# A change to a kernel

A Trainium2 kernel in raw Bass. Each change is traced through the code before it is run; then its result is given, and at the end why.

## The inputs

From the reference program:

~~~python
D_MODEL = 2048
BATCH = 1
SEQ = 256
DEPTH = 1
MIX_WIDTH = D_MODEL
POOL_WIDTH = MIX_WIDTH // 2
RWKV_WIDTH = MIX_WIDTH - POOL_WIDTH
POOL_WINDOWS = (2, 4, 8, 16)
N_POOL_GROUPS = len(POOL_WINDOWS)
POOL_GROUP = POOL_WIDTH // N_POOL_GROUPS
HEAD_SIZE = 64
N_RWKV_HEADS = RWKV_WIDTH // HEAD_SIZE
D_DECAY_LORA = 64
D_AAA_LORA = 64
D_MV_LORA = 32
D_GATE_LORA = 160
D_FF = 4 * D_MODEL
D_PLE = 256
NORM_EPS = 1e-6
GN_EPS = 64e-5
SHIFT_WIDTH = 3 * RWKV_WIDTH + D_DECAY_LORA + D_AAA_LORA + D_GATE_LORA
IN_WIDTH = POOL_WIDTH + SHIFT_WIDTH
GLA_HEADS = 4
GLA_DK = D_MODEL // 16
GLA_DV = D_MODEL // 8
GLA_GATE_RANK = 16
GLA_GATE_TAU = 16.0
GLA_CHUNK = 64
CONV_WIDTH = 4
NSA_HEADS = 8
NSA_KV_HEADS = 2
NSA_GROUP = NSA_HEADS // NSA_KV_HEADS
NSA_HEAD_DIM = 128
CMP_BLOCK = 32
CMP_STRIDE = 16
CMP_HIDDEN = 128
SEL_BLOCK = 64
SEL_TOPK = 16
WINDOW = 512
Q_BLOCK = 128
D_FF_2 = -(-8 * D_MODEL // (3 * 256)) * 256
EPS = 1e-6
NEG = -1e30
GLA_QK = GLA_HEADS * GLA_DK
def setup_inputs(seed=0):
    out = dict(first_inputs(seed))
    for name, value in second_inputs(seed + 1).items():
        if name != "x":
            out[name + "_2"] = value
    return out
def setup_inputs(seed=0):
    import zlib
    import numpy as np
    out = dict(_drawn_inputs(seed))
    spreads = {}
    factors = {'attn_norm': 3.089,
     'k_k': 6.054,
     'gn_g': 6.863,
     'gn_b': 6.575,
     'mlp_norm': 2.685,
     'ple_norm': 174.383,
     'attn_norm_g_2': 4.241,
     'gla_gate_w2_2': 3.24,
     'gla_gate_b_2': 64.0,
     'gla_norm_g_2': 6.719,
     'nsa_q_norm_g_2': 8.0,
     'nsa_kc_norm_g_2': 200.0,
     'nsa_ks_norm_g_2': 26.646,
     'nsa_kw_norm_g_2': 23.585,
     'cmp_k_pos_2': 8.0,
     'cmp_v_pos_2': 22.983,
     'ffn_norm_g_2': 12.669}
    for name, (base, spread) in spreads.items():
        noise = np.random.default_rng([zlib.crc32(name.encode()), seed]).standard_normal(out[name].shape)
        drawn = base * np.exp(spread * noise) if base else spread * noise
        out[name] = __import__('jax').numpy.asarray(drawn.astype(out[name].dtype))
    for name, factor in factors.items():
        out[name] = (out[name] * factor).astype(out[name].dtype)
    return out
~~~

## The kernel

This version passes the check below. Parts that the changes do not touch are left out, as marked.

~~~python
from contextlib import ExitStack
import numpy as np
import concourse.bass as bass
from concourse import mybir
F32 = mybir.dt.float32
ALU = mybir.AluOpType
ACT = mybir.ActivationFunctionType
AX = mybir.AxisListType.X
P = 128
T = 256
TT = T // P
D = 2048
KT = D // P
CW = 512
# ... lines 15 to 17 left out
RW = 1024
HM = RW // P
C = 64
NCH = T // C
KAPPA = float(np.exp(-0.5))
GN_EPS = 64e-5
LEVELS = (2, 4, 8, 16, 32)
# ... lines 25 to 93 left out
def build(nc, inp, consts, out):
# ... lines 95 to 105 left out
        if ap.tensor.name == "arena":
# ... lines 107 to 114 left out
    ring = sbuf("ring", [P, 2, KT * CW], *((2048 * j, 2048) for j in range(8)))
# ... lines 116 to 128 left out
    arena = sbuf("arena", [P, NA], *R32_AT)
    PS = ctx.enter_context(nc.psum_tensor("PS", [P, 8, 512], F32))
    S = {n: ctx.enter_context(nc.semaphore(n)) for n in SIGNALS.split()}
    def con(name):
        at, n = CONST_AT[name]
        return cst[:, at:at + n]
# ... lines 135 to 144 left out
    def area(at, *dims):
        n = int(np.prod(dims))
        assert at + n <= NA, (at, dims)
        return split(arena[:, at:at + n], dims)
    def over(ap, n):
        return ap.unsqueeze(1).broadcast_to([ap.shape[0], n, ap.shape[1]])
    def along(ap, n):
        return ap.unsqueeze(len(ap.shape)).broadcast_to(list(ap.shape) + [n])
    ident, tri, eye64 = con("ident"), con("tri"), con("eye64")
# ... lines 154 to 160 left out
    def unit_at(s, j):
        return ring[:, s, 2048 * j:2048 * (j + 1)]
    def half_at(s, q):
        return ring[:, s, 1024 * q:1024 * (q + 1)]
    def slot(s):
        return ring[:, s, :].rearrange("p (k n) -> p k n", k=KT)
    LO, HI = slice(0, C), slice(C, P)
    HALF = [LO, HI]
    ss, ms, sq, rs = (small[:, 2 * i:2 * i + 2] for i in range(4))
    gnm, gnv, gns = (small[:, 8 + 16 * i:24 + 16 * i] for i in range(3))
    ZW = T + 1
    Z = area(0, 27, ZW)
    zr, zk, zv = (Z[:, 8 * i:8 * i + 8, 1:ZW] for i in range(3))
    B = 27 * ZW
    tmp1, tmp2, lw, ga, kk = (area(B + 2048 * i, HM, T) for i in range(5))
    AR_AT = B + 5 * 2048
    AR = area(AR_AT, HM, NCH, P)
    BK = area(AR_AT + 4096, HM, NCH, P)
    SD_AT = AR_AT + 8192
    PEND = area(SD_AT + 512, HM, NCH)
    ZSB = area(SD_AT + 544, HM, C)
    prow = area(AR_AT + 4096, 2, P)
    G = area(B, HM, 2, NCH, P)
    DTi = area(AR_AT + 4096, HM, NCH, C)
    Di = area(AR_AT + 6144, HM, NCH, C)
    Fi = area(B + 4 * 2048, HM, NCH, C)
    UVa = [area(AR_AT + 6144, 2, HM, 2, C), area(B + 4 * 2048, 2, HM, 2, C)]
    def UV(c):
        return UVa[c // 2][:, c % 2]
    xflat = xs[:, :, :].rearrange("p a b -> p (a b)")
    HIW1 = [area(Z_AT, 2048), xflat[:, RW:RW + 2048]]
# ... lines 192 to 195 left out
    def BKtok(c):
        v = area(8 * ZW + c * 1024, 1024) if c < 2 else xflat[:, 0:RW]
        return v.rearrange("p (m j) -> p m j", m=HM)
    bonus = zr
    Ytok = area(16 * ZW, TT, RW)
    waup = xflat[:, 0:RW]
    PW = T + 16
    ZP = xflat[:, RW:RW + HM * PW].rearrange("p (m t) -> p m t", m=HM)
    PB = [xflat[:, RW + HM * PW + i * PW:RW + HM * PW + (i + 1) * PW] for i in range(2)]
    SD = [area(SD_AT, HM, C), area(16 * ZW + RW, HM, C)]
    DIF = area(AR_AT + 4096, HM, T)
    GT = area(B + 2048, HM, T)
    XN1 = area(AR_AT, TT, D)
    n1_diagonal = XN1[:, 1, 0:TT * P].rearrange("p (t j) -> p t j", t=TT)
    chunk_sums = small[:, 56:64].rearrange("p (t c) -> p t c", t=TT)
    gain4 = small[:, 64:80]
    scaled_sums = small[:, 80:88].rearrange("p (t c) -> p t c", t=TT)
    rs_fin, rs_n4, rs_sq, rs_gate, rs_n5, scaled_ss = (small[:, 88 + 2 * i:90 + 2 * i] for i in range(6))
# ... lines 214 to 216 left out
    RB = con("levels")[:, 0:T]
    frow = area(25088, P)[0:16]
    poolw = ring[:, 1, 0:2048].rearrange("p (q n) -> p q n", q=8)
    gup, gup2 = ring[:, 1, 2048:3072], ring[0:32, 1, 3072:4096]
# ... lines 221 to 235 left out
    VTOK = area(0, TT, RW)
# ... lines 237 to 239 left out
    OT = area(GC + 4096, TT, RW)
# ... lines 241 to 257 left out
    GDEC = small[:, 8:8 + GH * NCH].rearrange("p (h c) -> p h c", h=GH)
# ... lines 259 to 281 left out
    N_WAG, N_KRV, N_POOL, N_SMALL, N_OUT, N_F1, N_GATE = 0, 1, 7, 9, 10, 14, 46
# ... lines 283 to 287 left out
    UNITS = {4: (0, 1, 2, 3), 3: (0, 1, 2), 2: (0, 2)}
# ... lines 289 to 302 left out
    SUM = {"out": 4, "ffn1": 8, "gate": 24, "first2": 28, "out2": 32, "ffn2": 36, "end": 52}
# ... lines 304 to 310 left out
    def _(sp):
# ... lines 312 to 363 left out
        sp.dma_start(waup[LO], W["w_up"]).then_inc(S["waup_loaded"], 16)
# ... lines 365 to 376 left out
        sp.wait_ge(S["s_ready"], NCH - 1)
# ... lines 378 to 410 left out
        for g in range(4):
            sp.wait_ge(S["sum_step"], SUM["end"] - 3 + g)
# ... lines 413 to 415 left out
    def _(pe):
# ... lines 417 to 428 left out
        def three(dst, weights, tokens, first, last, early=False):
# ... lines 430 to 452 left out
        def turn(p, c):
            pe.wait_ge(S["sum_step"], CLOSES[p] + c + 1)
# ... lines 455 to 502 left out
        pe.wait_ge(S["z_copied"], 1)
# ... lines 504 to 507 left out
        def split_kr(n):
            pe.wait_ge(S["z_copied"], n)
# ... lines 510 to 521 left out
        def krv(n):
            loaded(n)
            pe.wait_ge(S["z_copied"], n)
# ... lines 525 to 533 left out
        heads(lambda m: waup[LO, m * P:(m + 1) * P], lambda m: Z[LO, 24, 1:ZW])
# ... lines 535 to 537 left out
        heads(lambda m: con("headones"), lambda m: tmp2[:, m, :])
        split_kr(4)
        pe.wait_ge(S["head_acts"], 2)
        heads(lambda m: waup[HI, m * P:(m + 1) * P], lambda m: Z[HI, 24, 1:ZW])
# ... lines 542 to 544 left out
        heads(lambda m: con("headones"), lambda m: tmp1[:, m, :])
# ... lines 546 to 548 left out
        for g in range(2 * (NCH - 1)):
# ... lines 550 to 556 left out
        pe.wait_ge(S["z_copied"], 8)
        def chunk_scores(m):
            if m >= 2:
                pe.wait_ge(S["score_masked"], 2 * m - 2)
            for c in range(NCH):
                for e in range(2):
                    mm = pe.matmul(PS[:, (2 * m + e) % 4, c * P:(c + 1) * P], BK[HALF[e], m, c, :], AR[HALF[e], m, c, :],
                                   start=True, stop=True)
                    if c == NCH - 1:
                        mm.then_inc(S["score_ready"], 1)
        def pool_tile(q, half):
            n, f = N_POOL + q // 4, q % 4
            if half == 0:
                if f == 0:
                    loaded(n)
                if q < 2:
                    pe.wait_ge(S["bk_copied"], 2 * (NCH - 1))
                elif q != 5:
                    pe.wait_ge(S["z_copied"], 7 + q if q < 5 else 8 + q)
            for k in range(8 * half, 8 * half + 8):
                mm = pe.matmul(PS[:, pool_bank(q), 0:T], slot(n % 2)[:, k, f * P:(f + 1) * P], actT[:, k, :],
                               start=(k == 0), stop=(k == KT - 1))
            if half:
                mm.then_inc(S["w_used"], 1)
        def pool_half(x):
            pool_tile(2 + x // 2, x % 2)
        for m in range(HM):
# ... lines 584 to 590 stand in the diff
                    for e in range(2):
                        h = HALF[e]
                        at = (m % 2 * NCH + c) * C
# ... lines 594 to 600 stand in the diff
            for g in range(4):
                if lv == 0:
                    pe.wait_ge(S["d_ready"], g + 1)
                else:
                    pe.wait_ge(S["d_added"], 4 * (lv - 1) + g + 1)
# ... lines 606 to 611 stand in the diff
                    if g >= 2:
                        pe.wait_ge(S["d_added"], 4 * lv + g - 1)
                    inverse_group(g, 4 + g % 2, lambda h, m, c, e: DTi[h, m, c, :], lambda h, m, c, e: Fi[h, m, c, :])\
                        .then_inc(S["df_ready"], 1)
                inverse_group(g, g, lambda h, m, c, e: Fi[h, m, c, :], lambda h, m, c, e: DTi[h, m, c, :])\
# ... lines 617 to 631 stand in the diff
        def state_part(c):
            for m in range(HM):
                for e in range(2):
                    pe.matmul(y_out(c, e, m), AR[HALF[e], m, c, C:P], SD[c % 2][HALF[e], m, :], start=(m == 0), stop=False)
        def chunk_part(c):
            for m in range(HM):
                for e in range(2):
                    mm = pe.matmul(y_out(c, e, m), G[:, m, e, c, C:P], UV(c)[:, m, e, :], start=False, stop=(m == HM - 1))
            mm.then_inc(S["y_ready"], 1)
# ... lines 641 to 653 stand in the diff
                for e in range(2):
                    mm = pe.matmul(PS[HALF[e], 1, m * C:(m + 1) * C], DTi[HALF[e], m, c, :], ZSB[HALF[e], m, :],
                                   start=True, stop=True)
            mm.then_inc(S["u_ready"], 1)
            if c < 3:
                pool_half(6 + 2 * c)
            pe.wait_ge(S["u_placed0"], c + 1)
            pe.wait_ge(S["u_placed1"], c + 1)
            if c < NCH - 1:
                for m in range(HM):
                    for e in range(2):
                        mm = pe.matmul(PS[HALF[e], 2, m * C:(m + 1) * C], BKtok(c)[:, m, e * C:(e + 1) * C],
# ... lines 666 to 671 stand in the diff
                for k in range(2):
                    g = m // 2
                    mm = pe.matmul(PS[:, m // 2, m % 2 * T:(m % 2 + 1) * T],
                                   poolw[:, 2 * g + k, m % 2 * P:(m % 2 + 1) * P], ZP[:, 2 * g + k, 16:PW],
                                   start=(k == 0), stop=(k == 1))
            mm.then_inc(S["w_used"], 1)
        def gate_up(h):
            for weights, tokens in ((gup, Z[:, 25, 1:ZW]), (gup2, Z[0:32, 26, 1:ZW])):
# ... lines 680 to 685 left out
        pe.wait_ge(S["z_copied"], 16)
        mix_pool(0)
        pe.wait_ge(S["gup_loaded"], 32)
        for h in range(2):
            pe.wait_ge(S["y_copied"], h + 1)
            gate_up(h)
        mix_pool(1)
        for t in range(TT):
            pe.wait_ge(S["gate_copied"], t + 1)
            pe.wait_ge(S["yn_ready"], t + 1)
            for m in range(HM):
# ... lines 697 to 703 stand in the diff
        for i in range(F1_PARTS):
            if i == F1_PARTS - 1:
                pe.wait_ge(S["ptok_loaded"], 32)
                for t in range(TT):
                    for k in range(2):
                        pe.transpose(PS[:, 4, k * T + t * P:k * T + (t + 1) * P], ptok[:, t, k * P:(k + 1) * P], ident)
                pe.transpose(PS[:, 5, 0:16], frow, ident[0:16, 0:16]).then_inc(S["side_turned"], 1)
            for c in range(4):
                if c < 2:
                    pe.wait_ge(S["sum_step"], i * 4 + (SUM["ffn1"] - 1 + c))
# ... lines 714 to 716 left out
            for g in range(4):
                if g < 2:
                    pe.wait_ge(S["ffn1_relu"], i * 4 + (3 + g))
                else:
                    pe.wait_ge(S["sum_step"], i * 4 + (SUM["ffn1"] + g - 1))
# ... lines 722 to 728 left out
        def project(c):
            pe.wait_ge(S["x_low"], XSPLIT["n3"] + 8)
            pe.wait_ge(S["sum_step"], SUM["gate"] + c)
# ... lines 732 to 737 left out
        for c in range(4):
            pe.wait_ge(S["sum_step"], SUM["gate"] + c - 1)
# ... lines 740 to 743 left out
        for c in range(4):
            pe.wait_ge(S["sum_step"], SUM["gate"] + min(c + 3, 4))
# ... lines 746 to 750 left out
        def half_unit(n, q):
# ... lines 752 to 755 left out
            for f in range(2):
                c = slice(f * P, (f + 1) * P)
                for k in range(4):
                    dst, x = pair[g][:, f, h * T:(h + 1) * T], (XH[:, k0 + k, :], actT[:, k0 + k, :])
                    first, last = k0 + k == 0, k0 + k == KT - 1
                    if n in (N_KSVS, N_KWVW) and h == 1:
                        mm = three(dst, (x[0][:, c], x[1][:, c]), (wh[:, k, :], wl[:, k, :]), first, last)
                    else:
                        mm = three(dst, (wh[:, k, c], wl[:, k, c]), x, first, last)
# ... lines 765 to 911 left out
        pe.wait_ge(S["gs_step"], GH * (NCH - 1))
# ... lines 913 to 919 left out
        def first_half(*qs):
            for q in qs:
                n, j, e, c = N_OUT2 + q // 8, q % 8 // 2, q % 2, q // 4
                if q % 4 == 0 and c >= 2:
                    pe.wait_ge(S["sum_step"], SUM["first2"] + 2 * c - 3)
# ... lines 925 to 947 left out
        pe.matmul(PS[:, 3, 480:480 + 2 * NB], con("ones"), KCSQ, start=True, stop=True).then_inc(S["k_sums"], 1)
# ... lines 949 to 986 left out
        pe.wait_ge(S["sum_step"], SUM["first2"] + 2)
# ... lines 988 to 994 left out
        for c in range(4):
            n = N_REST2 + c // 2
            if c >= 2:
                pe.wait_ge(S["sum_step"], SUM["out2"] + c - 1)
# ... lines 999 to 1009 left out
        def ffn2_part(n, groups, silus, sums, i=None, per=F2_N):
# ... lines 1011 to 1013 left out
            for m in range(groups):
                if m == 0:
                    pe.wait_ge(S["sum_step"], at(sums - 1, 4))
# ... lines 1017 to 1021 left out
                if m == 0:
                    pe.wait_ge(S["sum_step"], at(sums, 4))
# ... lines 1024 to 1026 left out
            for g in range(4):
                if g < 2:
                    pe.wait_ge(S["ffn2_scaled" if g == 0 else "ffn2_mul"], at(silus + groups, F2_GROUPS))
                else:
                    pe.wait_ge(S["sum_step"], at(sums + g - 1, 4))
# ... lines 1032 to 1037 left out
    def _(act):
        steps = [0]
        def link(ins):
            steps[0] += 1
            ins.then_inc(S["act_step"], 1)
            act.wait_ge(S["act_step"], steps[0])
        def copy(dst, src, scale=1.0):
            return act.activation(dst, src, ACT.Copy, scale=scale)
# ... lines 1046 to 1048 left out
        def squares(p, c):
            act.wait_ge(S["sum_step"], CLOSES[p] + c + 1)
# ... lines 1051 to 1072 left out
        def high(n, js, i=None, per=2, units=UNITS[4], free=False):
            for j in js:
                if j % 2 == 0:
                    v = 16 * (n // 2 + 1)
                    act.wait_ge(S[f"w_loaded{2 * (n % 2) + j // 2}"], v if i is None else i * (8 * per) + v)
                if not free:
                    act.wait_ge(S["w_used"], used(n - 1, i, per, j + 1))
                copy(r32(HIW[j]), unit_at(n % 2, j)).then_inc(S["w_high"], counts(units, j))
# ... lines 1081 to 1086 left out
        copy(pcol[:], PS[:, 0, 0:2 * P]).then_inc(S["z_copied"], 1)
        act.wait_ge(S["z_copied"], 1)
        for j in range(1, KT // 2, 2):
            act.wait_ge(S["norm_turned"], j + 1)
            for q in range(2):
                k = 2 * j + q
                ins = copy(actT[:, k, :], PS[:, 4 + j % 4, q * T:(q + 1) * T], col("attn_norm", k))
# ... lines 1094 to 1096 left out
        for h in range(2):
            copy(r32(XH1[:, 8 * h:8 * h + 8, :], True), actT[:, 8 * h:8 * h + 8, :]).then_inc(S["x1_high"], 1)
        def high1(n, *js):
            for j in js:
# ... lines 1101 to 1104 left out
                copy(r32(HIW1[j % 2], True), unit_at(n % 2, j)).then_inc(S["in_high"], 1)
        high1(1, 0, 1)
        act.wait_ge(S["w_used"], used(N_WAG))
        copy(Z[:, 24:26, 1:ZW], half(0)[:, 0:2, :])
        copy(Z[0:32, 26, 1:ZW], half(0)[0:32, 2, :]).then_inc(S["z_copied"], 1)
        act.wait_ge(S["wag_shifted"], 1)
        act.activation(Z[LO, 24, 1:ZW], Z[LO, 24, 1:ZW], ACT.Tanh).then_inc(S["wa_ready"], 1)
        act.activation(Z[:, 25, 1:ZW], Z[:, 25, 1:ZW], ACT.Sigmoid)
        act.activation(Z[0:32, 26, 1:ZW], Z[0:32, 26, 1:ZW], ACT.Sigmoid).then_inc(S["wa_ready"], 1)
        def z_out(n):
            act.wait_ge(S["w_used"], used(n))
            at = (8, 12, 0, 4, 16, 20)[n - N_KRV]
            if n <= N_KRV + 3:
                ins = copy(by_half(Z[:, at:at + 4, 1:ZW]), out_rows(n % 2))
            else:
                ins = copy(Z[:, at:at + 4, 1:ZW], half(n % 2))
            ins.then_inc(S["z_copied"], 1)
# ... lines 1122 to 1141 left out
        link(act.activation(tmp2, lw, ACT.Exp, scale=KAPPA))
# ... lines 1143 to 1149 left out
        copy(kk.rearrange("p m t -> p (m t)"), banks4).then_inc(S["head_acts"], 1)
        z_out(6)
        for g in range(2 * (NCH - 1)):
            c, m0 = g // 2, g % 2 * 4
            act.wait_ge(S["bk_turned"], g + 1)
            copy(BKtok(c)[:, m0:m0 + 4, :], PS[:, 4 + g % 4, :].rearrange("p (m j) -> p m j", m=4)).then_inc(S["bk_copied"], 1)
        def pool_in(q):
            act.wait_ge(S["w_used"], used(N_POOL + q // 4, unit=q % 4 + 1))
            copy(ZP[:, q, 16:PW], PS[:, pool_bank(q), 0:T]).then_inc(S["z_copied"], 1)
        pool_in(0)
        pool_in(1)
# ... lines 1161 to 1187 stand in the diff
        def mixer_high(q):
            copy(r32(XH[:, 4 * q:4 * q + 4, :]), actT[:, 4 * q:4 * q + 4, :]).then_inc(S["mixed_high"], 1)
        def pool_scaled(h):
            act.wait_ge(S["w_used"], used(N_SMALL, unit=1 + 3 * h))
            for m in range(4 * h, 4 * h + 4):
                copy(actT[:, m, :], PS[:, m // 2, m % 2 * T:(m % 2 + 1) * T], col("pool_scale", m)).then_inc(S["pool_out"], 1)
            act.wait_ge(S["pool_out"], 4 * h + 4)
            mixer_high(h)
        def gate_out(h):
# ... lines 1197 to 1204 stand in the diff
        gate_out(0)
        high(N_OUT, (2,), free=True)
        gate_out(1)
        pool_scaled(1)
        for h in range(2):
            act.wait_ge(S["mixed"], h + 1)
            mixer_high(2 + h)
        for c in range(4):
            high(N_OUT + c, (3,))
            if c:
                norm_chunk("n2", "mlp_norm", c - 1)
            high(N_OUT + c + 1, (0, 1, 2))
        for i in range(F1_PARTS):
            for c in range(8):
                n = N_F1 + c
                high(n, (3,), i, 8)
# ... lines 1221 to 1223 left out
                if i == F1_PARTS - 1:
                    if c == 0:
                        act.wait_ge(S["side_turned"], 2)
                        copy(pT.rearrange("p k t -> p (k t)"), PS[:, 4, :]).then_inc(S["side_copied"], 1)
                    if c > 4:
                        norm_chunk("n3", "ple_norm", c - 5)
                high(n + 1, (0, 1, 2), i, 8)
# ... lines 1231 to 1233 left out
        for c in range(4):
            n = N_GATE + c
            high(n, (3,))
# ... lines 1237 to 1241 left out
            high(n + 1, (0, 1, 2))
            act.wait_ge(S["w_used"], used(n))
            act.wait_ge(S["rs_ready"], 2)
            act.wait_ge(S["sum_step"], SUM["gate"] + c)
# ... lines 1246 to 1248 left out
        def high_half(n, *qs):
            for q in qs:
# ... lines 1251 to 1254 left out
                elif q % 2:
# ... lines 1256 to 1258 left out
                copy(r32(HIH[q % 4]), half_at(n % 2, q)).then_inc(S["w_high"], 1)
        for c in range(4):
            n = N_GLA + c
            high(n, (3,))
# ... lines 1263 to 1268 left out
            if c < 3:
                high(n + 1, (0, 1, 2))
# ... lines 1271 to 1286 left out
        copy(r32(SWH), SW).then_inc(S["w_high"], 1)
# ... lines 1288 to 1299 left out
        link(act.activation(Q1, Q1, ACT.Exp, scale=-1.0))
# ... lines 1301 to 1328 left out
        def v_copy(t):
            act.wait_ge(S["gv_turned"], t + 1)
            copy(VTOK[:, t, :], PS[:, 4 + 2 * t:6 + 2 * t, :].rearrange("p b n -> p (b n)")).then_inc(S["gkv_copied"], 1)
        def o_copy(t):
            act.wait_ge(S["go_ready"], 2 * t + 2)
            copy(OT[:, t, :], PS[:, 4:6, :].rearrange("p b n -> p (b n)")).then_inc(S["o_copied"], 1)
        act.wait_ge(S["gk_turned"], 1)
        copy(KTOK.rearrange("p t h d -> p (t h d)"), PS[:, 6:8, :].rearrange("p b n -> p (b n)")).then_inc(S["gkv_copied"], 1)
# ... lines 1337 to 1341 left out
        for i in range(2):
            copy(XC[i][:, :, 30:31], PS[:, 2, i * CB:(i + 1) * CB].unsqueeze(2)).then_inc(S["side_copied"], 1)
        act.wait_ge(S["nk_ready"], 2)
        o_copy(0)
        def o_root(t):
            act.wait_ge(S["gn_var"], TT + t + 1)
            act.activation(small[:, 32:36], small[:, 28:32], ACT.Sqrt).then_inc(S["gn_root"], 1)
        def high_first(*qs):
            for q in qs:
# ... lines 1351 to 1361 left out
                copy(r32(HIO[q % 4]), half_at(n % 2, q % 8)).then_inc(S["w_high"], 1)
# ... lines 1363 to 1379 left out
        for i in range(4):
            act.wait_ge(S["on_read"], i + 1)
            copy(r32(XH2[:, 2 * i:2 * i + 2, :]), actT[:, 2 * i:2 * i + 2, :]).then_inc(S["gla_high"], 1)
# ... lines 1383 to 1391 left out
        copy(VCMP.rearrange("p v d -> p (v d)"), PS[0:NB, 3, P:P + KVH * DH]).then_inc(S["side_copied"], 1)
# ... lines 1393 to 1425 left out
        high(N_REST2, (1, 2, 3), free=True)
# ... lines 1427 to 1451 left out
    def _(v):
        steps = [0]
        def link(ins):
            steps[0] += 1
            ins.then_inc(S["dve_step"], 1)
            v.wait_ge(S["dve_step"], steps[0])
# ... lines 1458 to 1487 left out
        def low(n, js, i=None, per=2, units=UNITS[4]):
            for j in js:
                v.wait_ge(S["w_high"], split_count(n, j, i, per) + (counts(units, j) - 1))
                u = unit_at(n % 2, j)
                v.tensor_tensor(r32(u), u, high_of(HIW[j]), ALU.subtract).then_inc(S["w_low"], counts(units, j))
        def add_out(w, g, at, by=None):
# ... lines 1494 to 1499 left out
            ins.then_inc(S["sum_step"], 1)
# ... lines 1501 to 1504 left out
        link(v.tensor_tensor_reduce(out=XN1[:, 1, :], in0=xs[:, 1, :], in1=xs[:, 1, :], scale=1.0, scalar=0.0,
                                    op0=ALU.mult, op1=ALU.add, accum_out=ss[:, 1:2]))
# ... lines 1507 to 1510 left out
        v.wait_ge(S["z_copied"], 1)
# ... lines 1512 to 1517 left out
        for h in range(2):
            v.wait_ge(S["x1_high"], h + 1)
            x = slice(8 * h, 8 * h + 8)
            v.tensor_tensor(r32(XL1[h], True), actT[:, x, :], high_of(XH1[:, x, :], True), ALU.subtract).then_inc(S["x1_low"], 1)
        def low1(n, *js):
            for j in js:
                v.wait_ge(S["in_high"], 4 * (n - N_KRV) + j + 1)
                u = unit_at(n % 2, j)
                v.tensor_tensor(r32(u), u, high_of(HIW1[j % 2], True), ALU.subtract).then_inc(S["in_low"], 1)
# ... lines 1527 to 1529 left out
        v.wait_ge(S["z_copied"], 2)
        v.tensor_tensor(DIF[:, 0:2, :], Z[:, 24:26, 0:T], Z[:, 24:26, 1:ZW], ALU.subtract)
        link(v.tensor_tensor(DIF[0:32, 2, :], Z[0:32, 26, 0:T], Z[0:32, 26, 1:ZW], ALU.subtract))
        for q, n in ((0, P), (1, P), (2, 32)):
            z = Z[0:n, 24 + q, 1:ZW]
            ins = v.scalar_tensor_tensor(z, DIF[0:n, q, :], pcol[0:n, mu + 24 + q:mu + 25 + q], z, ALU.mult, ALU.add)
        ins.then_inc(S["wag_shifted"], 1)
        v.wait_ge(S["wag_shifted"], 1)
        def shift(q, dif):
            link(v.tensor_tensor(dif, Z[:, 8 * q:8 * q + 8, 0:T], Z[:, 8 * q:8 * q + 8, 1:ZW], ALU.subtract))
            for m in range(HM):
                z = Z[:, 8 * q + m, 1:ZW]
                ins = v.scalar_tensor_tensor(z, dif[:, m, :], pcol[:, mu + 8 * q + m:mu + 8 * q + m + 1], z, ALU.mult, ALU.add)
# ... lines 1543 to 1546 left out
        v.wait_ge(S["z_copied"], 4)
# ... lines 1548 to 1556 left out
        for m in range(HM):
            ins = v.tensor_tensor_scan(lw[:, m, :], con("keep"), lw[:, m, :], 0.0, ALU.mult, ALU.add)
# ... lines 1559 to 1562 left out
        link(v.reciprocal(tmp1, tmp1))
        link(v.tensor_tensor(kk, kk, tmp1, ALU.mult))
        v.wait_ge(S["head_acts"], 3)
        lwc, kkc = (a.rearrange("p m (c j) -> p (m c) j", c=NCH) for a in (lw, kk))
        arf = AR.rearrange("p m c j -> p (m c) j")
        v.tensor_copy(PEND.rearrange("p m c -> p (m c)"), lwc[:, :, C - 1])
        v.wait_ge(S["z_copied"], 6)
# ... lines 1570 to 1573 left out
        for m in range(HM):
            ins = v.tensor_scalar(tmp1[:, m, :], ga[:, m, :], 1.0, col("k_a", m), ALU.subtract, ALU.mult)
        link(ins)
        link(v.scalar_tensor_tensor(zk, tmp1, 1.0, zk, ALU.add, ALU.mult))
# ... lines 1578 to 1582 left out
        def chunks(a):
            return a.rearrange("p m (c j) -> p m c j", c=NCH)
        v.tensor_tensor(AR[:, :, :, C:P], chunks(zr), chunks(lw), ALU.mult).then_inc(S["ar_ready"], 1)
        for e in range(2):
            h = HALF[e]
# ... lines 1588 to 1591 left out
        v.wait_ge(S["z_copied"], 8)
        v.wait_ge(S["zeroed"], 3)
        shift(2, tmp2).then_inc(S["v_ready"], 1)
        v.wait_ge(S["v_ready"], 1)
        for g in range(2 * HM):
            m, e = g // 2, g % 2
# ... lines 1598 to 1612 stand in the diff
            return PS[:, b, :].rearrange("p (q j) -> p q j", q=8)
        v.wait_ge(S["bonus_done"], 1)
        for lv in range(len(LEVELS)):
            mask = con("levels")[:, lv * C:(lv + 1) * C]
            for g in range(4):
                v.wait_ge(S["f_ready"], 4 * lv + g + 1)
                v.tensor_tensor(eight(Fi, g), bank8(g), over(mask, 8), ALU.mult).then_inc(S["f_masked"], 1)
            for g in range(4):
                if lv < len(LEVELS) - 1:
                    v.wait_ge(S["df_ready"], 4 * lv + g + 1)
                    v.tensor_tensor(eight(Di, g), bank8(4 + g % 2), eight(Di, g), ALU.add).then_inc(S["d_added"], 1)
                v.wait_ge(S["dft_ready"], 4 * lv + g + 1)
                v.tensor_tensor(eight(DTi, g), bank8(g), eight(DTi, g), ALU.add).then_inc(S["dt_added"], 1)
# ... lines 1626 to 1639 stand in the diff
                link(v.tensor_tensor(then, PS[:, 2, :].rearrange("p (m i) -> p m i", m=HM), now, ALU.add))
# ... lines 1641 to 1664 stand in the diff
        for t in range(TT):
            v.wait_ge(S["yn_turned"], t + 1)
            tok = slice(t * P, (t + 1) * P)
            for m in range(HM):
                ins = v.scalar_tensor_tensor(actT[:, 8 + m, tok], PS[:, 4 + 2 * t + m // 4, m % 4 * P:(m % 4 + 1) * P],
                                             col("gn_g", m), bonus[:, m, tok], ALU.mult, ALU.add)
# ... lines 1671 to 1678 left out
        for c in range(4):
            low(N_OUT + c, (3,))
            if c:
                tokens_low("n2", "mlp_norm", c - 1)
            low(N_OUT + c + 1, (0, 1, 2))
            add_out(used(N_OUT + c), c % 2, columns(c))
        for i in range(F1_PARTS):
            for c in range(8):
                n = N_F1 + c
                low(n, (3,), i, 8)
# ... lines 1689 to 1699 left out
                if 1 <= c <= 4:
                    v.wait_ge(S["ffn1_high"], i * 4 + c)
                    tiles = slice(4 * (c - 1), 4 * c)
                    v.tensor_tensor(r32(actT[:, tiles]), RQ[(c - 1) % 2], high_of(XH[:, tiles]), ALU.subtract).then_inc(S["ffn1_low"], 1)
                low(n + 1, (0, 1, 2), i, 8)
                if c >= 4:
                    add_out(used(n, i, 8), c % 2, columns(c - 4), rs_sq)
        def scale_residual(c):
# ... lines 1708 to 1711 left out
            v.tensor_tensor(r, r, over(fing[:, c], TT), ALU.mult).then_inc(S["chunk_scaled"], 1)
        for c in range(4):
            n, r = N_GATE + c, xs[:, :, columns(c)]
            low(n, (3,))
# ... lines 1716 to 1720 left out
            low(n + 1, (0, 1, 2))
# ... lines 1722 to 1724 left out
            v.tensor_tensor(r, r, gate_sb, ALU.add).then_inc(S["sum_step"], 1)
        def low_half(n, *qs):
            for q in qs:
                v.wait_ge(S["w_high"], half_count(n, q))
                u = half_at(n % 2, q)
                v.tensor_tensor(r32(u), u, high_of(HIH[q % 4]), ALU.subtract).then_inc(S["w_low"], 1)
# ... lines 1731 to 1784 left out
        def level_diffs(*levels):
            for n in levels:
# ... lines 1787 to 1790 left out
                v.tensor_tensor(halves(WD[n % 2], w, 1), halves(LB, w, 1), ref, ALU.subtract).then_inc(S["level_diff"], 1)
# ... lines 1792 to 1798 left out
        def add_scores(*levels):
            for n in levels:
# ... lines 1801 to 1806 left out
                if n:
                    v.tensor_tensor(sc, sc, tmp, ALU.add).then_inc(S["gsc_summed"], 1)
# ... lines 1809 to 1829 left out
        v.tensor_tensor(r32(SW), SW, high_of(SWH), ALU.subtract).then_inc(S["w_low"], 1)
# ... lines 1831 to 1915 left out
        def low_first(*qs):
            for q in qs:
# ... lines 1918 to 1920 left out
                v.tensor_tensor(r32(u), u, high_of(HIO[q % 4]), ALU.subtract).then_inc(S["w_low"], 1)
        def add_first(c):
# ... lines 1923 to 1926 left out
            ins.then_inc(S["sum_step"], 1)
        def o_norm(t):
# ... lines 1929 to 1932 left out
            v.tensor_scalar(ov, om, 1.0 / GDV, EPS, ALU.mult, ALU.add).then_inc(S["gn_var"], 1)
            v.wait_ge(S["gn_root"], TT + t + 1)
            link(v.reciprocal(osq, osq))
            v.tensor_tensor(o, o, along(osq, GDV), ALU.mult).then_inc(S["on_ready"], 1)
        def scores_out(t, s):
            nk = (t + 1) * P
            for h in range(NH):
                u = (t * 2 + s) * NH + h
                v.wait_ge(S["sc_ready"], u + 1)
                v.scalar_tensor_tensor(PSW[t][:, s, h, :], PS[:, u % 3, 0:nk], QRS[:, t, h:h + 1],
                                       con("causal")[:, 2 * P - nk:2 * P] if t else con("causal")[:, P:2 * P],
                                       ALU.mult, ALU.add).then_inc(S["sc_read"], 1)
# ... lines 1945 to 1956 left out
        def probs(t, s):
# ... lines 1958 to 1964 left out
            v.tensor_tensor(a, a, along(WT[:, t, s, :], a.shape[2]), ALU.mult).then_inc(S["prob_ready"], 1)
# ... lines 1966 to 1974 left out
        def attention_low(t, kv):
            v.wait_ge(S["att_high"], t * KVH + kv + 1)
            k = 8 + kv * GRP
            v.tensor_tensor(r32(actT[:, k:k + GRP, t * P:(t + 1) * P]), PS[:, kv, :].rearrange("p (h t) -> p h t", h=GRP),
                            high_of(XH2[:, k:k + GRP, t * P:(t + 1) * P]), ALU.subtract).then_inc(S["att_out"], 1)
# ... lines 1980 to 1990 left out
        def mixed_low(i):
            v.wait_ge(S["gla_high"], i + 1)
            x = slice(2 * i, 2 * i + 2)
            v.tensor_tensor(r32(actT[:, x, :]), actT[:, x, :], high_of(XH2[:, x, :]), ALU.subtract).then_inc(S["gla_low"], 1)
# ... lines 1995 to 2016 left out
        v.tensor_scalar(KCSQ, PS[:, 3, 480:480 + 2 * NB], 1.0 / DH, EPS, ALU.mult, ALU.add).then_inc(S["k_var"], 1)
# ... lines 2018 to 2062 left out
        def ffn2_part(n0, groups, muls, i=None, last=False):
# ... lines 2064 to 2066 left out
            for c, (units, after) in enumerate(zip(plan, plan[1:])):
# ... lines 2068 to 2073 left out
                if c % 2 == 0 and 2 <= c <= 2 * groups:
# ... lines 2075 to 2077 left out
                    v.tensor_tensor(r32(actT[:, tiles]), RQ[1], high_of(HTH[:, tiles]), ALU.subtract).then_inc(S["ffn2_low"], 1)
# ... lines 2079 to 2096 left out
    def _(pool):
        steps = [0]
        def link(ins):
            steps[0] += 1
            ins.then_inc(S["pool_step"], 1)
            pool.wait_ge(S["pool_step"], steps[0])
# ... lines 2103 to 2111 left out
        pool.wait_ge(S["v_ready"], 1)
# ... lines 2113 to 2117 left out
        for m in range(HM):
            pool.wait_ge(S["z_copied"], 9 + m)
# ... lines 2120 to 2129 left out
        pool.wait_ge(S["sum_step"], 2)
# ... lines 2131 to 2143 left out
        pool.dma_start(fing.rearrange("p c n -> p (c n)"), W_final.unsqueeze(0).broadcast_to([P, D])).then_inc(S["fing_loaded"], 16)
# ... lines 2145 to 2201 left out
~~~

## The check

Each version is built for the chip and then run in the instruction-level simulator with its race detector on. The run must end, and the outputs must be finite and agree with the reference within bounds. A version can fail by a data race, a semaphore race, a deadlock, NaN or inf, wrong values, a read of memory that it has not written, or a refusal by the build. The simulator fills memory that was never written with NaN and refuses most reads of bytes that still belong to an earlier tile.

## Change 1, to the kernel above

~~~diff
--- before.py
+++ after.py
@@ -584,7 +584,6 @@
             chunk_scores(m)
             if m % 2:
                 pool_tile(m // 4, m // 2 % 2)
-        pe.wait_ge(S["dt_ready"], 1)
         def inverse_group(g, bank, lhs, rhs):
             for m in range(2 * g, 2 * g + 2):
                 for c in range(NCH):
@@ -594,7 +593,15 @@
                         mm = pe.matmul(PS[h, bank, at:at + C], lhs(h, m, c, e), rhs(h, m, c, e), start=True, stop=True)
             return mm
         for g in range(4):
+            pe.wait_ge(S["dt_ready"], g + 1)
+            pe.wait_ge(S["score_masked"], 2 * HM - 3 + g)
             inverse_group(g, g, lambda h, m, c, e: DTi[h, m, c, :], lambda h, m, c, e: eye64[h]).then_inc(S["d_turned"], 1)
+        def turn_v(c):
+            for m in range(HM):
+                for e in range(2):
+                    mm = pe.matmul(PS[HALF[1 - e], 4 + c, m * C:(m + 1) * C], zv[HALF[e], m, c * C:(c + 1) * C],
+                                   eye64[HALF[e]], start=True, stop=True)
+            mm.then_inc(S["v_turned"], 1)
         for lv in range(len(LEVELS)):
             last = lv == len(LEVELS) - 1
             pool_half(lv)
@@ -606,6 +613,10 @@
                     pe.wait_ge(S["dt_added"], 4 * (lv - 1) + g + 1)
                 inverse_group(g, g, lambda h, m, c, e: G[h, m, e, c, 0:C], lambda h, m, c, e: Di[h, m, c, :])\
                     .then_inc(S["f_ready"], 1)
+            if last:
+                pe.wait_ge(S["v_ready"], 1)
+                for c in range(2):
+                    turn_v(c)
             for g in range(4):
                 pe.wait_ge(S["f_masked"], 4 * lv + g + 1)
                 if not last:
@@ -617,15 +628,7 @@
                     .then_inc(S["dft_ready"], 1)
         pool_half(len(LEVELS))
         pe.wait_ge(S["dt_added"], 4 * len(LEVELS))
-        pe.wait_ge(S["v_ready"], 1)
-        pe.wait_ge(S["z_copied"], 13)
-        for c in range(NCH):
-            for m in range(HM):
-                for e in range(2):
-                    mm = pe.matmul(PS[HALF[1 - e], 4 + c, m * C:(m + 1) * C], zv[HALF[e], m, c * C:(c + 1) * C],
-                                   eye64[HALF[e]], start=True, stop=True)
-            mm.then_inc(S["v_turned"], 1)
-        pe.wait_ge(S["v_placed"], NCH)
+        pe.wait_ge(S["v_placed"], 2)
         pe.wait_ge(S["at_placed"], 2)
         def y_out(c, e, m):
             return PS[HALF[c % 2], 4 + 2 * (c // 2) + e, m * C:(m + 1) * C]
@@ -641,13 +644,15 @@
         for c in range(NCH):
             pe.wait_ge(S["s_placed0"], c + 1)
             pe.wait_ge(S["s_placed1"], c + 1)
+            if c >= 2:
+                pe.wait_ge(S["v_placed"], c + 1)
             for m in range(HM):
                 for e in range(2):
                     mm = pe.matmul(PS[HALF[e], 0, m * C:(m + 1) * C], G[:, m, e, c, 0:C], UV(c)[:, m, e, :],
                                    start=True, stop=True)
             mm.then_inc(S["zc_ready"], 1)
             state_part(c)
-            if c:
+            if 0 < c < NCH - 1:
                 chunk_part(c - 1)
             pe.wait_ge(S["zc_copied"], c + 1)
             for m in range(HM):
@@ -666,6 +671,12 @@
                                        UV(c)[:, m, e, :], start=True, stop=True)
                 mm.then_inc(S["s_ready"], 1)
                 pool_half(7 + 2 * c)
+                if c < 2:
+                    if c == 0:
+                        pe.wait_ge(S["z_copied"], 13)
+                    turn_v(c + 2)
+                else:
+                    chunk_part(c)
         chunk_part(NCH - 1)
         def mix_pool(h):
             for m in range(4 * h, 4 * h + 4):
@@ -697,7 +708,8 @@
                 mm = pe.transpose(PS[:, 4 + 2 * t + m // 4, m % 4 * P:(m % 4 + 1) * P], Ytok[:, t, m * P:(m + 1) * P], ident)
             mm.then_inc(S["yn_turned"], 1)
         for c in range(4):
-            pe.wait_ge(S["sum_step"], SUM["out"] + c - 1)
+            if c:
+                pe.wait_ge(S["sum_step"], SUM["out"] + c - 1)
             split_tokens(N_OUT + c, pair[c % 2], lambda k: XH[:, k, :], lambda k: actT[:, k, :],
                          ready=(lambda q: pe.wait_ge(S["sum_step"], 1 + q)) if c == 0 else None,
                          after={0: lambda: turn("n2", c - 1)} if c else None)
@@ -1161,27 +1173,20 @@
         for g in range(4):
             act.wait_ge(S["d_turned"], g + 1)
             copy(Di[:, 2 * g:2 * g + 2].rearrange("p m c j -> p (m c j)"), PS[:, g, :]).then_inc(S["d_ready"], 1)
-        for q in range(2, 5):
-            pool_in(q)
-        for c in range(NCH):
+        def place_v(c):
             act.wait_ge(S["v_turned"], c + 1)
             for e in range(2):
                 h = HALF[1 - e]
                 ins = copy(UV(c)[h, :, e, :], PS[h, 4 + c, :].rearrange("p (m i) -> p m i", m=HM))
             ins.then_inc(S["v_placed"], 1)
-        for c in range(NCH):
-            act.wait_ge(S["u_ready"], c + 1)
-            copy(UV(c)[LO, :, 0, :], PS[LO, 1, :].rearrange("p (m i) -> p m i", m=HM)).then_inc(S["u_placed0"], 1)
-            if c < 3:
-                pool_in(5 + c)
-            if c < NCH - 1:
-                act.wait_ge(S["sd_ready"], c + 1)
-                copy(UV(c + 1)[LO, :, 0, :], SD[(c + 1) % 2][LO]).then_inc(S["s_placed0"], 1)
-            if c % 2:
-                t = c // 2
-                act.wait_ge(S["y_ready"], c + 1)
-                copy(Ytok[:, t, :].rearrange("p (m e i) -> p e m i", m=HM, e=2),
-                     PS[:, 4 + 2 * t:6 + 2 * t, :].rearrange("p e (m i) -> p e m i", m=HM)).then_inc(S["y_copied"], 1)
+        for q in range(2, 4):
+            pool_in(q)
+        act.wait_ge(S["f_ready"], 4 * len(LEVELS))
+        for e in range(2):
+            copy(G[HALF[e], :, e, :, 0:C], AR[HALF[e], :, :, 0:C]).then_inc(S["at_placed"], 1)
+        place_v(0)
+        place_v(1)
+        pool_in(4)
         def group_root(t):
             act.wait_ge(S["gn_var"], t + 1)
             act.activation(gns, gnv, ACT.Sqrt).then_inc(S["gn_root"], 1)
@@ -1197,8 +1202,25 @@
             act.wait_ge(S["w_used"], used(N_SMALL, unit=2 + h))
             copy(GT[:, 4 * h:4 * h + 4, :].rearrange("p m t -> p (m t)"), banks4[:, 1024 * h:1024 * (h + 1)])\
                 .then_inc(S["gate_copied"], 1)
-        group_root(0)
-        high(N_OUT, (0,), free=True)
+        for c in range(NCH):
+            act.wait_ge(S["u_ready"], c + 1)
+            copy(UV(c)[LO, :, 0, :], PS[LO, 1, :].rearrange("p (m i) -> p m i", m=HM)).then_inc(S["u_placed0"], 1)
+            if c < 3:
+                pool_in(5 + c)
+            if c < NCH - 1:
+                act.wait_ge(S["sd_ready"], c + 1)
+                copy(UV(c + 1)[LO, :, 0, :], SD[(c + 1) % 2][LO]).then_inc(S["s_placed0"], 1)
+            if c < 2:
+                place_v(c + 2)
+            elif c == 2:
+                group_root(0)
+            else:
+                high(N_OUT, (0,), free=True)
+            if c % 2:
+                t = c // 2
+                act.wait_ge(S["y_ready"], c + 1)
+                copy(Ytok[:, t, :].rearrange("p (m e i) -> p e m i", m=HM, e=2),
+                     PS[:, 4 + 2 * t:6 + 2 * t, :].rearrange("p e (m i) -> p e m i", m=HM)).then_inc(S["y_copied"], 1)
         pool_scaled(0)
         group_root(1)
         high(N_OUT, (1,), free=True)
@@ -1598,15 +1620,16 @@
             v.wait_ge(S["score_ready"], g + 1)
             v.tensor_tensor(G[:, m, e], PS[:, g % 4, :].rearrange("p (c j) -> p c j", c=NCH), over(tri, NCH), ALU.mult)\
                 .then_inc(S["score_masked"], 1)
-        v.wait_ge(S["score_masked"], 2 * HM)
-        for e in range(2):
-            h = HALF[e]
-            l1 = con("level1")[h].unsqueeze(1).unsqueeze(1).broadcast_to([C, HM, NCH, C])
-            ins = v.tensor_tensor(DTi[h], G[h, :, e, :, 0:C], l1, ALU.mult)
-        link(ins)
-        dtf = DTi.rearrange("p m c j -> p (m c) j")
-        v.tensor_tensor(dtf, dtf, over(eye64, HM * NCH), ALU.add).then_inc(S["dt_ready"], 1)
-        v.wait_ge(S["dt_ready"], 1)
+            if e:
+                v.wait_ge(S["score_masked"], g + 1)
+                for k in range(2):
+                    h = HALF[k]
+                    ins = v.tensor_tensor(DTi[h, m], G[h, m, k, :, 0:C], over(con("level1")[h], NCH), ALU.mult)
+                link(ins)
+                ins = v.tensor_tensor(DTi[:, m], DTi[:, m], over(eye64, NCH), ALU.add)
+                if m % 2:
+                    ins.then_inc(S["dt_ready"], 1)
+        v.wait_ge(S["dt_ready"], 4)
         def eight(a, g):
             return a[:, 2 * g:2 * g + 2].rearrange("p m c j -> p (m c) j")
         def bank8(b):
@@ -1626,14 +1649,29 @@
         v.memset(SD[0], 0.0)
         for e in range(2):
             v.memset(UV(0)[HALF[e], :, e, :], 0.0).then_inc(S[f"s_placed{e}"], 1)
-        for e in range(2):
-            h = HALF[e]
-            v.tensor_copy(G[h, :, e, :, 0:C], AR[h, :, :, 0:C]).then_inc(S["at_placed"], 1)
+        gsq = area(8 * ZW, 16, C)
+        def group_squares(t):
+            v.wait_ge(S["y_copied"], t + 1)
+            y = Ytok[:, t, :].rearrange("p (h i) -> p h i", h=16)
+            link(v.tensor_reduce(gnm, y, AX, ALU.add))
+            link(v.tensor_scalar(gnm, gnm, 1.0 / C, None, ALU.mult))
+            link(v.tensor_tensor(y, y, along(gnm, C), ALU.subtract))
+            link(v.tensor_tensor(gsq, y, y, ALU.mult))
+        def group_variance():
+            link(v.tensor_reduce(gnv, gsq, AX, ALU.add))
+            v.tensor_scalar(gnv, gnv, 1.0 / C, GN_EPS, ALU.mult, ALU.add).then_inc(S["gn_var"], 1)
+        def group_scaled(t):
+            y = Ytok[:, t, :].rearrange("p (h i) -> p h i", h=16)
+            v.wait_ge(S["gn_root"], t + 1)
+            link(v.reciprocal(gns, gns))
+            v.tensor_tensor(y, y, along(gns, C), ALU.mult).then_inc(S["yn_ready"], 1)
         for c in range(NCH):
             v.wait_ge(S["zc_ready"], c + 1)
             v.tensor_copy(ZSB.rearrange("p m i -> p (m i)"), PS[:, 0, :]).then_inc(S["zc_copied"], 1)
             v.wait_ge(S["u_ready"], c + 1)
             v.tensor_copy(UV(c)[HI, :, 1, :], PS[HI, 1, :].rearrange("p (m i) -> p m i", m=HM)).then_inc(S["u_placed1"], 1)
+            if c == 2:
+                group_squares(0)
             if c < NCH - 1:
                 v.wait_ge(S["s_ready"], c + 1)
                 now, then = SD[c % 2], SD[(c + 1) % 2]
@@ -1641,24 +1679,17 @@
                 v.tensor_tensor(then, then, along(PEND[:, :, c], C), ALU.mult).then_inc(S["sd_ready"], 1)
                 v.wait_ge(S["sd_ready"], c + 1)
                 v.tensor_copy(UV(c + 1)[HI, :, 1, :], then[HI]).then_inc(S["s_placed1"], 1)
-        gsq = area(8 * ZW, 16, C)
-        for t in range(TT):
-            v.wait_ge(S["y_copied"], t + 1)
-            y = Ytok[:, t, :].rearrange("p (h i) -> p h i", h=16)
-            link(v.tensor_reduce(gnm, y, AX, ALU.add))
-            link(v.tensor_scalar(gnm, gnm, 1.0 / C, None, ALU.mult))
-            link(v.tensor_tensor(y, y, along(gnm, C), ALU.subtract))
-            link(v.tensor_tensor(gsq, y, y, ALU.mult))
-            link(v.tensor_reduce(gnv, gsq, AX, ALU.add))
-            v.tensor_scalar(gnv, gnv, 1.0 / C, GN_EPS, ALU.mult, ALU.add).then_inc(S["gn_var"], 1)
-            v.wait_ge(S["gn_root"], t + 1)
-            link(v.reciprocal(gns, gns))
-            v.tensor_tensor(y, y, along(gns, C), ALU.mult).then_inc(S["yn_ready"], 1)
+            if c == 2:
+                group_variance()
+        group_scaled(0)
+        low(N_OUT, (0,))
+        group_squares(1)
+        group_variance()
+        group_scaled(1)
         def mixer_low(q):
             v.wait_ge(S["mixed_high"], q + 1)
             x = actT[:, 4 * q:4 * q + 4, :]
             v.tensor_tensor(r32(x), x, high_of(XH[:, 4 * q:4 * q + 4, :]), ALU.subtract).then_inc(S["sum_step"], 1)
-        low(N_OUT, (0,))
         mixer_low(0)
         low(N_OUT, (1, 2))
         mixer_low(1)
~~~

### Trace

**Step 1. The hunks, in order.**
- PE, before `inverse_group`: the single `dt_ready` wait goes. Per group g there is now `dt_ready` g+1 and `score_masked` `2 * HM - 3 + g`. Banks 0-3.
- PE: `turn_v(c)` is defined. It reads `zv`, writes bank 4+c and increments `v_turned`.
- PE, last level: `turn_v(0)` and `turn_v(1)` run between the F matmuls and the DT matmuls.
- PE, after the levels: the four-chunk turn and its `z_copied` 13 wait go; `v_placed` falls from NCH to 2.
- PE chunk loop: `v_placed` c+1 for c >= 2; `chunk_part(c - 1)` only for c = 1, 2; after `s_ready` and `pool_half(7 + 2 * c)` come `turn_v(2)`, `turn_v(3)`, or `chunk_part(2)`.
- PE, output projection: the `sum_step` wait is skipped at c = 0.
- ACT: `place_v`; `at_placed` moves here from DVE; `place_v(2)`, `place_v(3)`, `group_root(0)` and `high` go inside the chunk loop.
- DVE: `DTi` is built per m; the group norm is split into parts placed around c = 2; `low(N_OUT, (0,))` moves.

**Step 2. Score banks against the turn of D.** Scores use bank `(2 * m + e) % 4`. The last users of banks 0, 1, 2, 3 are groups 12, 13, 14, 15. The waits ask for 13, 14, 15, 16, so each bank has been read by its last mask before `inverse_group(g, g, ...)` overwrites it. `dt_ready` rises at m = 1, 3, 5, 7, which covers rows 2g and 2g+1. Total 4, matching `v.wait_ge(S["dt_ready"], 4)`.

**Step 3. Does the early `DTi` write hit `BK` while scores still read it?** Both start at AR_AT + 4096. `BK` has 512 floats per m and `DTi` 256, so `DTi[:, m]` lies in `BK[m // 2]`. At m = 0 it lies in `BK[0]`, whose scores finished with `score_ready` 2, which DVE has waited for. At m = 7 it lies in `BK[3]`, long finished. `Di`, at AR_AT + 6144, is `BK[4..7]`; ACT writes it after `d_turned`, behind all scores. No clash here.

**Step 4. The last level.** `turn_v(0)` and `turn_v(1)` write banks 4 and 5. These were read by the `d_added` adds of level 3; the F loop at lv = 4 waits `d_added` up to 4*3+4 = 16, all of them. `df` is not computed at the last level. The pool tiles under way cannot be using 4 and 5, because `df` used those while tiles 2 and 3 ran. Free.

`UV(0)` and `UV(1)` lie in `UVa[0]`, the bytes of `Di`. ACT waits `f_ready` 20 before `place_v(0)`, and `Di` has no later reader. The same wait covers the overwrite of `G[HALF[e], :, e, :, 0:C]`, last read by those F matmuls. The copy on ACT has both sides in SBUF with equal shapes [64, 8, 4, 64]. Legal, and PE waits `at_placed` 2.

**Step 5. Can the reordered waits block each other?** PE reaches `pool_half(4)`, which needs `z_copied` 11, that is `pool_in(2)`; ACT does that before its `f_ready` wait. `pool_in(4)` follows `place_v(1)` and waits for tile 4, finished by `pool_half(5)`. PE then needs `v_placed` 2 and `at_placed` 2, both earlier on ACT. In the chunk loop `z_copied` 13 is `pool_in(4)`, before ACT's loop. `v_placed` 3 comes from ACT's c = 0 trip and 4 from c = 1. No cycle appears.

**Step 6. `zv` is now read inside the chunk loop: who else owns those bytes?** ZW is 257. `zv` is rows 16 to 23 of `Z`, so floats 4112 to 6167. `SD = [area(SD_AT, HM, C), area(16 * ZW + RW, HM, C)]` puts `SD[1]` at 4112 + 1024 = 5136, 512 floats long, to 5647. That is inside `zv`: relative floats 1024 to 1535, the end of row 3, all of row 4 (1028 to 1284) and nearly all of row 5 (1285 to 1541).

Trip c = 0 on DVE: `v.wait_ge(S["s_ready"], c + 1)`, then `now, then = SD[c % 2], SD[(c + 1) % 2]`, so `then` is `SD[1]`, and `link(v.tensor_tensor(then, PS[:, 2, :]...` writes all of it on 128 partitions.

Trip c = 0 on PE: `mm.then_inc(S["s_ready"], 1)`, then `pool_half(7)`, then `z_copied` 13, then `turn_v(2)`. For m = 4 this reads `zv[HALF[e], 4, 128:192]`, relative floats 1028 + 1 + 128 = 1157 to 1220. Those are bytes of `SD[1]`.

Does anything hold DVE back until `turn_v(2)` has read? DVE's only waits before the write are `zc_ready` 1, `u_ready` 1 and `s_ready` 1, all raised earlier on PE. Does anything hold PE until DVE has written? `z_copied` 13 comes from ACT's `pool_in(4)`, which knows nothing of `SD`. So a read and a write of the same bytes stand unordered. Row 5 is hit likewise. On any schedule where DVE gets there first, with eight pool matmuls ahead of PE, v of chunk 2 for m = 4 and 5 is really state.

Before the change all four chunks were turned ahead of the loop, so `SD[1]` was written only when `zv` was dead; the moved read lost that.

**Step 7. `turn_v(3)` at c = 1.** It reads `zv[..., 4, 192:256]`, again in `SD[1]`. PE passed `s_placed1` 2 at the start of c = 1, which DVE raises after its `SD[1]` writes. Here the order exists, and it is the wrong one: chunk 3's v for m = 4 and 5 is certainly overwritten. That would give wrong values even without the race.

**Step 8. Bank 7 at c = 2.** `y_out(2, e, m)` is LO of banks 6 + e, so `state_part(2)` writes bank 7 LO. `turn_v(3)` filled both halves of bank 7, and `place_v(3)` on ACT reads `PS[h, 4 + c, :]` for both. ACT at c = 1 raises `s_placed0` to 3 and only then runs `place_v(3)`. PE at c = 2 waits `s_placed0` 3, `s_placed1` 3 and `v_placed` 3, not 4. So the matmul write and the ACT read of bank 7 are unordered. The Trainium skill's PSUM page says hardware does not arbitrate two engines in one bank and quadrant. A second race.

**Step 9. The remaining places.** `UV(2)` and `UV(3)` lie over `Fi`; `place_v(2)` follows `u_ready` 1, which is after `dt_added` 20, so `Fi` is done. `Ytok` half 0 covers 4112 to 5135, also `zv`; ACT writes it after `y_ready` 2, raised by `chunk_part(1)` in PE's c = 2 trip, after `turn_v(3)`. `gsq` at 8 * ZW covers `BKtok(0)`, read at c = 0 only, and DVE runs `group_squares(0)` after `u_ready` 3. The skipped `sum_step` 3 wait is replaced by `ready` for c = 0; the body of `split_tokens` is left out.

**Step 10. Weighing.** The build has nothing evident to refuse and no wait cycle shows. The first fault met is the unordered DVE write of `SD[1]` against the PE read of `zv` in `turn_v(2)` at c = 0. The bank 7 conflict follows at c = 2. Wrong values are certain from c = 1 but appear only at the output comparison, after the detector would have stopped. The forecast is a data race.

Verdict before the run: it fails with a data race (chance of passing: 2 in 100).

### Result

The version failed with a data race.

~~~text
RaceCondition: Single-core race (core 0)
READ(arena) without proper synchronization with prior op WRITE(arena) which is DVE instruction #213, but this READ is only synchronized with DVE instructions through #211.
Prior Instruction I-19767 : DVE TensorTensor wait:S[dve_step]>=23 out=[dt.float32@arena_set+5136:[[26560, 128], [1, 512]]] in=[dt.float32@arena_set+5136:[[26560, 128], [1, 512]], dt.float32@arena_set+25883:[[26560, 128], [4, 8], [0, 64]]] op=AluOpType.mult  update:S[sd_ready]++1
Current Instruction I-2937 :  PE Matmult out=[dt.float32@PS_set+265472:[[4096, 64], [1, 64]]] in=[dt.float32@cst_set+640:[[1596, 64], [1, 64]], dt.float32@arena_set+5269:[[26560, 64], [1, 64]]] start_tensor_calc=True stop_tensor_calc=True tile_size=(64, 64) tile_position=(0, 64) 
~~~

## Trying a fix

Step 6 found it: the message's write at 5136 is DVE's multiply into `SD[1]`, its read at 5269 PE's `turn_v(2)` at m = 4. Both turns must precede the first `s_ready`; step 8's bank 7 conflict additionally requires `v_placed` 4 before `state_part(2)`.

~~~diff
--- before.py
+++ after.py
@@ -646,5 +646,5 @@
             pe.wait_ge(S["s_placed1"], c + 1)
             if c >= 2:
-                pe.wait_ge(S["v_placed"], c + 1)
+                pe.wait_ge(S["v_placed"], NCH)
             for m in range(HM):
                 for e in range(2):
@@ -655,4 +655,8 @@
             if 0 < c < NCH - 1:
                 chunk_part(c - 1)
+            if c == 0:
+                pe.wait_ge(S["z_copied"], 13)
+                turn_v(2)
+                turn_v(3)
             pe.wait_ge(S["zc_copied"], c + 1)
             for m in range(HM):
@@ -672,9 +676,5 @@
                 mm.then_inc(S["s_ready"], 1)
                 pool_half(7 + 2 * c)
-                if c < 2:
-                    if c == 0:
-                        pe.wait_ge(S["z_copied"], 13)
-                    turn_v(c + 2)
-                else:
+                if c == 2:
                     chunk_part(c)
         chunk_part(NCH - 1)
~~~

DVE waits `s_ready` 1 before writing `SD[1]`, and PE now raises it after reading `zv` for chunks 2 and 3. ACT raises `z_copied` 13 before its loop, and `v_placed` 4 in trip c = 1 before it waits for `y_ready` 2, so neither wait closes a cycle. The main risk is hidden: ACT's `high(N_OUT, (0,), free=True)` now precedes `y_ready` 4, and the place of `HIW[0]` is left out. Passing is likelier than not. Chance of passing: 76 in 100.

The patched version failed with a data race.

~~~text
RaceCondition: Single-core race (core 0)
WRITE(arena_r16896_59) without proper synchronization with prior op READ(arena) which is PE instruction #2550, but this WRITE is only synchronized with PE instructions through #2538.
Prior Instruction I-3247 :  PE Matmult out=[dt.float32@PS_set+266048:[[4096, 64], [1, 64]]] in=[dt.float32@arena_set+16859:[[26560, 128], [1, 64]], dt.float32@arena_set+13019:[[26560, 128], [1, 64]]] start_tensor_calc=False stop_tensor_calc=False tile_size=(128, 64) tile_position=(0, 64) 
Current Instruction I-17969 : ACT Activation wait:S[w_loaded0]>=96 out=[dt.float32r@arena_r16896_59_set:[[2048, 128], [1, 2048]]] in=[dt.float32@ring_set:[[16384, 128], [1, 2048]], 0, 1, 0] func=ActivationFunctionType.Copy  update:S[w_high]++1
~~~

### A second try, on top of the first

The first fault is gone; another, which it hid, now shows. PE's read is `chunk_part(3)`: 13019 lies in `G`, and 16859 in `UV(3)` at m = 5, e = 1, because `UVa[1]` starts at 15131, `UV(3)` at 16155, and 704 floats follow. Its 64 floats reach 16922. ACT's write is the 2048 floats from 16896, written by `high(N_OUT, (0,), free=True)`, the likely place of `HIW[0]`. The change put that call in trip c = 3 behind `u_ready` 4, which PE raises before `chunk_part(3)`. The repair can put the write behind `y_ready` 4. After the loop ACT has waited for it, as before the change. `group_root(0)` touches only `small` and may stay.

~~~diff
--- before.py
+++ after.py
@@ -1215,6 +1215,4 @@
             elif c == 2:
                 group_root(0)
-            else:
-                high(N_OUT, (0,), free=True)
             if c % 2:
                 t = c // 2
@@ -1222,4 +1220,5 @@
                 copy(Ytok[:, t, :].rearrange("p (m e i) -> p e m i", m=HM, e=2),
                      PS[:, 4 + 2 * t:6 + 2 * t, :].rearrange("p e (m i) -> p e m i", m=HM)).then_inc(S["y_copied"], 1)
+        high(N_OUT, (0,), free=True)
         pool_scaled(0)
         group_root(1)
~~~

`y_ready` 4 follows the last read of `UV(3)`, so the split's write now comes after it, and the `w_high` order stays the same. DVE's `low(N_OUT, (0,))` waits for that split; ACT's loop waits for nothing after `group_scaled(0)`, so no cycle appears. What remains uncertain is the skipped `sum_step` 3 wait at c = 0, whose banks rest on left-out lines. Passing is likely. Chance of passing: 80 in 100.

The patched version passed the check.

The pass bears out both causes; the patched version was not run on a chip. The patch cures them. It gives up the overlap of the late turns with the state update, and of `high(N_OUT, (0,), free=True)` with `chunk_part(3)`. `v_placed` NCH also holds back the trip's first matmuls, which need only 3. The first try's "must precede" is too strong: `SD[1]` elsewhere would also end that fault. No run isolated the `v_placed` hunk. The place of `HIW[0]` is on left-out lines, but the second message gives it: its wait `w_loaded0` 96, its source at the start of the ring and its 2048 floats are those of `high(N_OUT, (0,), free=True)`.

## Why change 1 failed

Aliased views need an order between the last read through one and the first write through the other; this follows from the code and the messages. For `SD[1]` and `zv`, the first kernel turned all four chunks before `pe.wait_ge(S["v_placed"], NCH)`, and so before the first write of `SD[1]`. For the split, `y_ready` 4 stood between the reads of `UV(3)` and the write; `u_ready` 4 does not cover `chunk_part(3)`. A chip would be harmed by the first fault: `turn_v(3)` runs after `s_placed1` 2, so it reads state in place of v on every schedule (not run).

The trace in hindsight. The forecast was right, and step 6 decided it with the very read reported. The write it quotes is the add into `then`; the message names the multiply that follows, on the same bytes. Step 7 is false in part: "chunk 3's v for m = 4 and 5 is certainly overwritten". m = 4 is overwritten whole, m = 5 only in 58 of 64 floats (relative 1478 to 1535), and m = 3 loses its last 4. Step 4's reason on pool tiles does not hold: the tile under way at the last level is 4, started after the last `df`, so what tiles 2 and 3 did does not settle it. That tile 4 leaves banks 4 and 5 alone rests on `pool_bank`, left out.

Step 8's bank 7 race follows from the code, but no run reported it; the patched version removes it with `v_placed` NCH. The trace missed the race of the second run: step 1 lists `high` as moved into the loop, yet step 9 does not ask which bytes it writes.

To carry over. When reads of a buffer are moved later, or a write is moved earlier, list every buffer sharing its bytes, and check that each write there is still ordered after the reads that need the old contents.
